# A change to a kernel

A Trainium2 kernel in Tile for eight cores. Each change is traced through the code before it is run; then its result is given, and at the end why.

## The reference

~~~python
import jax, jax.numpy as jnp
from jax import lax
import numpy as np
D_MODEL = 1024
BATCH = 1
SEQ = 2048
DEPTH = 1
N_MIXERS = 2
N_POOL_LAYERS = (DEPTH + N_MIXERS - 1) // N_MIXERS
N_LRU_LAYERS = DEPTH // N_MIXERS
N_META = 16
POOL_WINDOWS = (2, 4, 8, 16)
N_POOL_GROUPS = len(POOL_WINDOWS)
POOL_GROUP = D_MODEL // N_POOL_GROUPS
LRU_WIDTH = D_MODEL
LRU_HEADS = 4
LRU_HEAD_DIM = LRU_WIDTH // LRU_HEADS
LRU_C = 8.0
CONV_WIDTH = 4
CONV_LEFT = 1
N_DIRS = 2
N_EXPERTS = 16
CAPACITY_FACTOR = 2
D_EXPERT = 2048
RMS_EPS = 1e-6
kernel_name = "hybrid_pool_rglru_ec_moe_encoder"
def _rmsnorm(x, g):
    xf = x.astype(jnp.float32)
    y = xf * lax.rsqrt(jnp.mean(xf * xf, axis=-1, keepdims=True) + RMS_EPS)
    return (y * g.astype(jnp.float32)).astype(x.dtype)
def _pool_mixer(u, w, scale):
    B, T, _ = u.shape
    uf = u.astype(jnp.float32)
    cs = jnp.pad(jnp.cumsum(uf, axis=1), ((0, 0), (1, 0), (0, 0)))
    t = jnp.arange(T)
    outs = []
    for g, win in enumerate(POOL_WINDOWS):
        sl = slice(g * POOL_GROUP, (g + 1) * POOL_GROUP)
        lo = jnp.clip(t - win // 2, 0, T)
        hi = jnp.clip(t + win - win // 2, 0, T)
        cnt = (hi - lo).astype(jnp.float32)[:, None]
        csg = cs[..., sl]
        mean = (jnp.take(csg, hi, axis=1) - jnp.take(csg, lo, axis=1)) / cnt
        outs.append(mean - uf[..., sl])
    p = jnp.stack(outs, axis=2).astype(u.dtype)
    y = jnp.einsum('btgc,gcd->btgd', p, w).reshape(B, T, D_MODEL)
    return y * scale
def _lru_combine(left, right):
    a1, b1 = left
    a2, b2 = right
    return a1 * a2, a2 * b1 + b2
def _rglru_mixer(u, w_in, conv_w, conv_b, w_gates, b_gates, lam, w_out):
    B, T, _ = u.shape
    xy = jnp.einsum('btd,de->bte', u, w_in)
    xb, yb = jnp.split(xy, 2, axis=-1)
    xp = jnp.pad(xb, ((0, 0), (CONV_LEFT, CONV_WIDTH - 1 - CONV_LEFT), (0, 0)))
    xc = conv_b + sum(xp[:, k:k + T] * conv_w[k] for k in range(CONV_WIDTH))
    xh = xc.reshape(B, T, LRU_HEADS, LRU_HEAD_DIM)
    xf = xc.astype(jnp.float32)
    hs = []
    for d in range(N_DIRS):
        gl = jnp.einsum('bthi,ghij->gbthj', xh, w_gates[d]) + b_gates[d][:, None, None]
        gates = jax.nn.sigmoid(gl.astype(jnp.float32)).reshape(2, B, T, LRU_WIDTH)
        r, i = gates[0], gates[1]
        log_a = -LRU_C * r * jax.nn.softplus(-lam[d].astype(jnp.float32))
        a = jnp.exp(log_a)
        b = jnp.sqrt(-jnp.expm1(2.0 * log_a)) * (i * xf)
        _, h = lax.associative_scan(_lru_combine, (a, b), axis=1, reverse=(d == 1))
        hs.append(h)
    hsum = (hs[0] + hs[1]).astype(u.dtype)
    return jnp.einsum('bte,ed->btd', hsum * jax.nn.gelu(yb), w_out)
def _expert_choice_ffn(u, router_w, w_gate, w_up, w_down):
    B, T, D = u.shape
    cap = CAPACITY_FACTOR * T // N_EXPERTS
    logits = jnp.einsum('btd,de->bte', u, router_w).astype(jnp.float32)
    aff = jax.nn.softmax(logits, axis=-1)
    g, idx = lax.top_k(jnp.swapaxes(aff, 1, 2), cap)
    flat_idx = idx.reshape(B, N_EXPERTS * cap)
    xs = jax.vmap(lambda ub, ib: ub[ib])(u, flat_idx).reshape(B, N_EXPERTS, cap, D)
    hid = jax.nn.silu(jnp.einsum('becd,edf->becf', xs, w_gate)) * \
        jnp.einsum('becd,edf->becf', xs, w_up)
    ys = jnp.einsum('becf,efd->becd', hid, w_down) * g[..., None].astype(u.dtype)
    out = jax.vmap(lambda yb, ib: jnp.zeros((T, D), u.dtype).at[ib].add(yb))(
        ys.reshape(B, N_EXPERTS * cap, D), flat_idx)
    return out
def setup_float32(seed: int = 0) -> dict:
    key = jax.random.key(0)
    ks = jax.random.split(key, 20)
    f32 = jnp.float32
    nrm = lambda k, s: jax.random.normal(k, s, f32)
    R, H, hd = LRU_WIDTH, LRU_HEADS, LRU_HEAD_DIM
    a8 = jax.random.uniform(ks[12], (N_LRU_LAYERS, N_DIRS, R), f32, 0.9, 0.999)
    s = a8 ** (1.0 / LRU_C)
    lam = jnp.log(s) - jnp.log1p(-s)
    return {
        "x": nrm(ks[0], (BATCH, SEQ, D_MODEL)),
        "meta_tokens": nrm(ks[1], (N_META, D_MODEL)),
        "norm_mix": 1.0 + 0.02 * nrm(ks[2], (DEPTH, D_MODEL)),
        "norm_ffn": 1.0 + 0.02 * nrm(ks[3], (DEPTH, D_MODEL)),
        "norm_final": 1.0 + 0.02 * nrm(ks[4], (D_MODEL,)),
        "pool_w": nrm(ks[5], (N_POOL_LAYERS, N_POOL_GROUPS, POOL_GROUP, POOL_GROUP)) * POOL_GROUP ** -0.5,
        "pool_scale": 1.0 + 0.02 * nrm(ks[6], (N_POOL_LAYERS, D_MODEL)),
        "lru_w_in": nrm(ks[7], (N_LRU_LAYERS, D_MODEL, 2 * R)) * D_MODEL ** -0.5,
        "lru_conv_w": nrm(ks[8], (N_LRU_LAYERS, CONV_WIDTH, R)) * CONV_WIDTH ** -0.5,
        "lru_conv_b": 0.01 * nrm(ks[9], (N_LRU_LAYERS, R)),
        "lru_w_gates": nrm(ks[10], (N_LRU_LAYERS, N_DIRS, 2, H, hd, hd)) * hd ** -0.5,
        "lru_b_gates": 0.01 * nrm(ks[11], (N_LRU_LAYERS, N_DIRS, 2, H, hd)),
        "lru_lambda": lam,
        "lru_w_out": nrm(ks[13], (N_LRU_LAYERS, R, D_MODEL)) * R ** -0.5,
        "router_w": nrm(ks[14], (DEPTH, D_MODEL, N_EXPERTS)) * D_MODEL ** -0.5,
        "moe_w_gate": nrm(ks[15], (DEPTH, N_EXPERTS, D_MODEL, D_EXPERT)) * D_MODEL ** -0.5,
        "moe_w_up": nrm(ks[16], (DEPTH, N_EXPERTS, D_MODEL, D_EXPERT)) * D_MODEL ** -0.5,
        "moe_w_down": nrm(ks[17], (DEPTH, N_EXPERTS, D_EXPERT, D_MODEL)) * D_EXPERT ** -0.5,
    }
def reference_float32(x, meta_tokens, norm_mix, norm_ffn, norm_final, pool_w, pool_scale,
              lru_w_in, lru_conv_w, lru_conv_b, lru_w_gates, lru_b_gates, lru_lambda,
              lru_w_out, router_w, moe_w_gate, moe_w_up, moe_w_down):
    B = x.shape[0]
    meta = jnp.broadcast_to(meta_tokens.astype(x.dtype)[None], (B, N_META, D_MODEL))
    h = jnp.concatenate([meta, x], axis=1)
    for i in range(DEPTH):
        u = _rmsnorm(h, norm_mix[i])
        j = i // N_MIXERS
        if i % N_MIXERS == 0:
            h = h + _pool_mixer(u, pool_w[j], pool_scale[j])
        else:
            h = h + _rglru_mixer(u, lru_w_in[j], lru_conv_w[j], lru_conv_b[j],
                                 lru_w_gates[j], lru_b_gates[j], lru_lambda[j], lru_w_out[j])
        h = h + _expert_choice_ffn(_rmsnorm(h, norm_ffn[i]), router_w[i],
                                   moe_w_gate[i], moe_w_up[i], moe_w_down[i])
    h = _rmsnorm(h, norm_final)
    return h[:, N_META:]
_drawn_inputs = setup_float32
def setup_float32(seed=0):
    import zlib
    import numpy as np
    out = dict(_drawn_inputs(seed))
    spreads = {}
    factors = {'meta_tokens': 6.924,
     'norm_mix': 3.501,
     'norm_ffn': 4.969,
     'norm_final': 2.862,
     'pool_scale': 3.45}
    for name, (base, spread) in spreads.items():
        noise = np.random.default_rng([zlib.crc32(name.encode()), seed]).standard_normal(out[name].shape)
        drawn = base * np.exp(spread * noise) if base else spread * noise
        out[name] = __import__('jax').numpy.asarray(drawn.astype(out[name].dtype))
    for name, factor in factors.items():
        out[name] = (out[name] * factor).astype(out[name].dtype)
    return out
def setup_inputs():
    return {k: jnp.asarray(v).astype(jnp.bfloat16) for k, v in setup_float32(0).items()}
def reference(**inputs):
    out = reference_float32(**{k: v.astype(jnp.float32) for k, v in inputs.items()})
    return jax.tree.map(lambda v: v.astype(jnp.bfloat16), out)
~~~

## The kernel

This version passes the check below. Parts that the changes do not touch are left out, as marked.

~~~python
import numpy as np
import ml_dtypes
import concourse.bass as bass
import concourse.expressions as ex
from concourse import mybir
from concourse.replica_groups import CoreAddress, get_dma_mask_from_physical, logical_to_physical_core_id
ACT = mybir.ActivationFunctionType
ALU = mybir.AluOpType
F32, BF16, FP16, I32 = mybir.dt.float32, mybir.dt.bfloat16, mybir.dt.float16, mybir.dt.int32
AX = mybir.AxisListType
D, T, TL, CAP = 1024, 2064, 258, 258
KX = (112, 96, 96)
J0, J1 = (0, 59, 155), (120, 216, 258)
OFF = (0, 120, 277)
NB = 380
SEGS = ((0, 0, 120, True), (1, 59, 120, False), (1, 120, 216, True), (2, 155, 216, False), (2, 216, 258, True))
WINS = (2, 4, 8, 16)
GROUPS = [list(range(8))]
NPASS = 6
KEY_LO = -104.0
EPS = 1e-6
NRING, NPRE = 12, 5
NEARLY = 5
CH = (256, 256, 256, 256)
def input_shard_spec():
    c = ("core_a", "core_b", "hbm")
    return {
        "moe_w_gate": (None, c, None, None),
        "moe_w_up": (None, c, None, None),
        "moe_w_down": (None, c, None, None),
    }
def _band_table():
    tab = np.zeros((8, 112, 5, NB), np.float32)
    for r in range(8):
        s = min(max(258 * r - 24, 0), 1760)
        for k in range(3):
# ... lines 37 to 43 left out
            tab[r, :, 4, cols] = eq
            for g, w in enumerate(WINS):
                lo = np.clip(tout - w // 2, 0, T)
                hi = np.clip(tout + w - w // 2, 0, T)
                band = (tin[:, None] >= lo) & (tin[:, None] < hi)
                tab[r, :, g, cols] = band / (hi - lo).astype(np.float32)[None] - eq
    return tab.astype(ml_dtypes.bfloat16)
C_ID, C_JM, C_J1, C_TRI, C_IOTA, C_V, C_G1, C_GL, C_GW, C_J17, C_K, C_END = 0, 128, 144, 145, 231, 317, 365, 366, 383, 400, 401, 412
GRID = (-104.0, -60.0, -40.0, -28.0, -20.0, -15.0, -12.0, -10.0, -8.5, -7.2, -6.0, -5.0, -4.2, -3.5, -2.8, -2.0, -1.0, 0.5)
def _const_table():
    c = np.zeros((128, C_END), np.float32)
    c[:, C_ID:C_ID + 128] = np.eye(128)
# ... lines 56 to 74 left out
    c[:, C_K + 10] = (-j + 3) * f[5]
    return c
def kernel(tc, ins, outs):
    nc = tc.nc
    out = outs[0]
    band_d = nc.inline_tensor(_band_table().reshape(8, 112, 5 * NB), name="bandtab")
    const_d = nc.inline_tensor(_const_table(), name="consttab")
    pid = nc.sync.partition_id()
    s0 = ex.smin(ex.smax(pid * 258 - 24, 0), 1760)
    SYNC = mybir.DependencyInfo(mybir.DependencyClass.Sync, mybir.DependencyReason.DATA)
    def after(inst, *others):
        for o in others:
            tc.add_manual_dep(inst.ins, o.ins.name, SYNC, reason="order")
    NOSYNC = mybir.DependencyInfo(mybir.DependencyClass.NoSync, mybir.DependencyReason.DATA)
    def behind_of(inst, *others):
        for o in others:
            tc.add_manual_dep(inst.ins, o.ins.name, NOSYNC, reason="issue order")
    from contextlib import ExitStack
    with ExitStack() as es:
        dram = es.enter_context(tc.tile_pool(name="dram", bufs=1, space=bass.MemoryType.DRAM))
        cst = es.enter_context(tc.sbuf_pool(name="cst", bufs=1))
        wring = es.enter_context(tc.sbuf_pool(name="wring", bufs=NRING))
        sel = es.enter_context(tc.sbuf_pool(name="sel", bufs=1))
        big = es.enter_context(tc.sbuf_pool(name="big", bufs=1))
        big2 = es.enter_context(tc.sbuf_pool(name="big2", bufs=2))
        rot = es.enter_context(tc.sbuf_pool(name="rot", bufs=2))
        rot4 = es.enter_context(tc.sbuf_pool(name="rot4", bufs=4))
        psm = es.enter_context(tc.psum_pool(name="psm", bufs=4))
        pst = es.enter_context(tc.psum_pool(name="pst", bufs=2))
        pss = es.enter_context(tc.psum_pool(name="pss", bufs=2))
        def mmtile(name):
            return psm.tile([128, 512], F32, name=name, tag="mm")
        def smtile(name):
            return pss.tile([128, 512], F32, name=name, tag="sm")
        def ring(name):
            return wring.tile([128, 4128], BF16, name=name, tag="w")
        r0, r1, r2, r3, r4 = [ring(f"pre{i}") for i in range(NPRE)]
        H = r0[0:112, 0:3072].rearrange("p (k d) -> p k d", k=3)
        band = r1[0:112, 0:5 * NB].rearrange("p (g j) -> p g j", g=5)
        GS = r1[0:112, 5 * NB:9 * NB].rearrange("p (g j) -> p g j", g=4)
        h1T = r2[:, 0:2064].rearrange("p (c j) -> p c j", c=8)
        sqT = r2[:, 2064:4128].rearrange("p (c j) -> p c j", c=8)
        pT = r3[:, 0:2064].rearrange("p (c j) -> p c j", c=8)
        xT = r3[:, 2064:4128].rearrange("p (c j) -> p c j", c=8)
        scr = big.tile([128, 6144], BF16, name="scr", tag="scr")
        M1 = scr[0:86, 0:2064].rearrange("p (c m j) -> p c m j", m=86, j=2)
        def scratch(lo, parts, n):
            return scr[0:parts, lo:lo + 2 * n].bitcast(F32)
        onesb = cst.tile([128, 128], BF16, name="onesb")
        nc.vector.memset(onesb[:], 1.0)
        epst = cst.tile([128, 1], F32, name="epst")
        nc.vector.memset(epst[:], EPS)
        ssq = sel.tile([128, 3], F32, name="ssq")
        rstd = sel.tile([128, 3], F32, name="rstd")
        nc.vector.memset(ssq[:], 1024.0)
        nc.scalar.preload_act_table_set("natural_log_exp_and_others")
        g24 = cst.tile([24, 128], BF16, name="g24")
        nc.scalar.dma_start(out=H[96:112, 0, :], in_=ins["meta_tokens"][:, :])
        for k in range(3):
            nc.sync.dma_start(out=H[0:96, k, :], in_=ins["x"][0][bass.ds(s0 + 96 * k, 96), :])
        ct = cst.tile([128, C_END], F32, name="ct")
        nc.scalar.dma_start(out=ct[:], in_=const_d[:, :])
        nc.sync.dma_start(out=r1[0:112, 0:5 * NB], in_=band_d[bass.ds(pid, 1), :, :].rearrange("o p f -> (o p) f"))
        for i, nm in enumerate(("norm_mix", "norm_ffn", "pool_scale")):
            nc.gpsimd.dma_start(out=g24[8 * i:8 * i + 8, :], in_=ins[nm][0].rearrange("(k p) -> k p", p=128))
        rw = cst.tile([128, 8, 16], BF16, name="rw")
        nc.gpsimd.dma_start(out=rw[:], in_=ins["router_w"][0].rearrange("(k p) e -> p k e", p=128))
        wp = r4[:, 0:2048].rearrange("p (c d) -> p c d", c=8)
        last_load = nc.sync.dma_start(out=wp, in_=ins["pool_w"][0].rearrange("g (c p) d -> p (g c) d", p=128))
        gfb = cst.tile([128, D], BF16, name="gfb")
        nc.sync.dma_start(out=gfb[:], in_=ins["norm_final"][:].rearrange("(o d) -> o d", o=1).broadcast_to([128, D]))
        pw = mmtile("pw")
        for _ in range(54):
            nc.tensor.matmul(pw[:, 0:128], lhsT=onesb[:], rhs=onesb[:], start=True, stop=True)
        nload = [0]
        late = []
        def load_w(e):
            wg, wu, wd = [], [], []
            def one(nm, src, shape_k, lst):
                t = ring(nm)
                tv = t[:, 0:4096].rearrange("p (k f) -> p k f", k=shape_k)
                dm = nc.sync.dma_start(out=tv, in_=src)
                nload[0] += 1
                if nload[0] > NEARLY:
                    after(dm, *late)
                lst.append(tv)
            for fc in range(4):
                for nm, lst in (("moe_w_gate", wg), ("moe_w_up", wu)):
                    one(f"{nm}{e}{fc}", ins[nm][0, e].rearrange("(k p) f -> p k f", p=128)[:, :, fc * 512:(fc + 1) * 512], 8, lst)
                    yield
            for fc in range(4):
                one(f"wd{e}{fc}", ins["moe_w_down"][0, e].rearrange("(k p) d -> p k d", p=128)[:, fc * 4:(fc + 1) * 4, :], 4, wd)
                yield
            W.append((wg, wu, wd))
        W = []
        lw0 = load_w(0)
        for _ in range(NEARLY):
            next(lw0)
        junk, junk2 = r0[:, 3072:4096], r2[:, 0:1024]
        nc.scalar.activation(out=junk[0:112, :], in_=H[0:112, 0, :], func=ACT.Square, accum_out=ssq[0:112, 0:1])
        nc.vector.scalar_tensor_tensor(out=junk2[0:96, :], in0=H[0:96, 1, :], scalar=1.0, in1=H[0:96, 1, :], op0=ALU.mult, op1=ALU.mult, accum_out=ssq[0:96, 1:2])
        nc.scalar.activation(out=junk[0:96, 0:640], in_=H[0:96, 2, 0:640], func=ACT.Square, accum_out=ssq[0:96, 2:3])
        ssx = sel.tile([128, 1], F32, name="ssx")
        nc.vector.scalar_tensor_tensor(out=junk2[0:96, 0:384], in0=H[0:96, 2, 640:1024], scalar=1.0, in1=H[0:96, 2, 640:1024], op0=ALU.mult, op1=ALU.mult, accum_out=ssx[0:96, :])
        ssq_i = nc.vector.tensor_tensor(out=ssq[0:96, 2:3], in0=ssq[0:96, 2:3], in1=ssx[0:96, :], op=ALU.add)
        nc.scalar.activation(out=rstd[:], in_=ssq[:], func=ACT.Ln, scale=1.0 / D, bias=epst[:])
        nc.scalar.activation(out=rstd[:], in_=rstd[:], func=ACT.Exp, scale=-0.5)
        for k in range(3):
            cs = slice(OFF[k], OFF[k] + J1[k] - J0[k])
            nc.vector.tensor_scalar(out=GS[0:KX[k], :, cs], in0=band[0:KX[k], 0:4, cs], scalar1=rstd[0:KX[k], k:k + 1], scalar2=None, op0=ALU.mult)
        identb = cst.tile([128, 128], BF16, name="identb")
        nc.vector.tensor_copy(out=identb[:], in_=ct[:, C_ID:C_ID + 128])
        identf = ct[:, C_ID:C_ID + 128]
        gT = pst.tile([128, 24], BF16, name="gT", tag="tr")
        nc.tensor.transpose(gT[:], g24[:], identb[0:24, 0:24])
        gcol = cst.tile([128, 24], F32, name="gcol")
        after(nc.vector.tensor_copy(out=gcol[:], in_=gT[:]), ssq_i)
        rwg = cst.tile([128, 8, 17], BF16, name="rwg")
        nc.gpsimd.memset(rwg[:], 0.0)
        nc.gpsimd.tensor_tensor(out=rwg[:, :, 0:16], in0=rw[:], in1=gcol[:, 8:16].unsqueeze(2).broadcast_to([128, 8, 16]), op=ALU.mult)
        sq17 = cst.tile([128, 17], BF16, name="sq17")
        nc.gpsimd.memset(sq17[:], 0.0)
        nc.gpsimd.memset(sq17[:, 16:17], 1.0)
        jmh = cst.tile([128, 16], FP16, name="jmh")
        nc.gpsimd.tensor_copy(out=jmh[:], in_=ct[:, C_JM:C_JM + 16])
        onesh = cst.tile([128, 128], FP16, name="onesh")
        nc.gpsimd.memset(onesh[:], 1.0)
        triM = cst.tile([128, 86], BF16, name="triM")
        nc.gpsimd.tensor_copy(out=triM[:], in_=ct[:, C_TRI:C_TRI + 86])
        iotaX = cst.tile([86, 86, 2], BF16, name="iotaX")
        nc.gpsimd.tensor_copy(out=iotaX[:], in_=ct[0:86, C_IOTA:C_IOTA + 86].unsqueeze(2).broadcast_to([86, 86, 2]))
        zrow = cst.tile([128, 688], BF16, name="zrow")
        nc.gpsimd.memset(zrow[:], 0.0)
        def banded(ps, dt, rhs):
            for k, a, b, st in SEGS:
                o = OFF[k] - J0[k]
                nc.tensor.matmul(ps[:, a:b], lhsT=H[0:KX[k], k, dt * 128:(dt + 1) * 128], rhs=rhs[0:KX[k], o + a:o + b], start=st, stop=True, skip_group_check=True)
        for c in range(8):
            ps = mmtile("psx")
            banded(ps, c, band[:, 4, :])
            if c % 2:
                nc.scalar.copy(out=xT[:, c, :], in_=ps[:, 0:TL])
            else:
                nc.vector.tensor_copy(out=xT[:, c, :], in_=ps[:, 0:TL])
        for c in range(8):
            ps = mmtile("psp")
            banded(ps, c, GS[:, c // 2, :])
            if c % 2:
                nc.scalar.activation(out=pT[:, c, :], in_=ps[:, 0:TL], func=ACT.Copy, scale=gcol[:, c:c + 1])
            else:
                nc.vector.tensor_scalar(out=pT[:, c, :], in0=ps[:, 0:TL], scalar1=gcol[:, c:c + 1], scalar2=None, op0=ALU.mult)
        plT = smtile("plT")
        def logit_part(dt):
            nc.tensor.matmul(plT[0:17, 0:TL], lhsT=rwg[:, dt, :], rhs=h1T[:, dt, :], start=(dt == 0), stop=False)
            nc.tensor.matmul(plT[0:17, 0:TL], lhsT=sq17[:], rhs=sqT[:, dt, :], start=False, stop=(dt == 7))
        with tc.manual_schedule(engines={mybir.EngineType.PE}):
            for dt in range(8):
                ps = mmtile("psh")
                g = dt // 2
                for c in range(2):
                    nc.tensor.matmul(ps[:, 0:TL], lhsT=wp[:, g * 2 + c, (dt % 2) * 128:(dt % 2 + 1) * 128], rhs=pT[:, g * 2 + c, :], start=(c == 0), stop=(c == 1))
                nc.vector.scalar_tensor_tensor(out=h1T[:, dt, :], in0=ps[:, 0:TL], scalar=gcol[:, 16 + dt:17 + dt], in1=xT[:, dt, :], op0=ALU.mult, op1=ALU.add)
                nc.scalar.activation(out=sqT[:, dt, :], in_=h1T[:, dt, :], func=ACT.Square)
                if dt >= 3:
                    logit_part(dt - 3)
            for dt in range(5, 8):
                logit_part(dt)
        lgT = scratch(2064, 17, TL)
        lgT_i = nc.vector.tensor_copy(out=lgT, in_=plT[0:17, 0:TL])
        plq = smtile("plq")
        for a in range(3):
            nc.tensor.transpose(plq[0:86, a * 17:(a + 1) * 17], lgT.rearrange("e (t a) -> e a t", a=3)[:, a, :], identf[0:17, 0:17])
        lg = plq[0:86, 0:51].rearrange("p (a e) -> p a e", e=17)
        rs2 = sel.tile([86, 3], F32, name="rs2")
        nc.scalar.activation(out=rs2[:], in_=lg[:, :, 16], func=ACT.Ln, scale=1.0 / D, bias=epst[0:86, :])
        nc.scalar.activation(out=rs2[:], in_=rs2[:], func=ACT.Exp, scale=-0.5)
        mx = sel.tile([86, 3], F32, name="mx")
        nc.vector.reduce_max(mx[:], lg[:, :, 0:16], axis=AX.X)
        z = sel.tile([86, 3, 16], F32, name="z")
        nc.vector.tensor_tensor(out=z[:], in0=lg[:, :, 0:16], in1=mx[:].unsqueeze(2).broadcast_to([86, 3, 16]), op=ALU.subtract)
        nc.vector.tensor_tensor(out=z[:], in0=z[:], in1=rs2[:].unsqueeze(2).broadcast_to([86, 3, 16]), op=ALU.mult)
        ez = sel.tile([86, 3, 16], F32, name="ez")
        nc.scalar.activation(out=ez[:], in_=z[:], func=ACT.Exp)
        se = sel.tile([86, 3], F32, name="se")
        nc.vector.reduce_sum(se[:], ez[:], axis=AX.X)
        lse_i = nc.scalar.activation(out=se[:], in_=se[:], func=ACT.Ln)
        allk = []
        for i in range(2):
            krep = scratch(2580 + 768 * i, 86, 384).rearrange("p (a s j) -> p a s j", a=3, s=8)
            nc.vector.tensor_tensor(out=krep, in0=z[:].rearrange("p a (s e) -> p a s e", e=2)[:, :, :, i].unsqueeze(3).broadcast_to([86, 3, 8, 16]),
                                    in1=se[:].unsqueeze(2).unsqueeze(3).broadcast_to([86, 3, 8, 16]), op=ALU.subtract)
            pr = smtile("pr")
            for a in range(3):
                nc.tensor.transpose(pr[:, a * 86:(a + 1) * 86], krep[:, a].rearrange("p s j -> p (s j)"), identf[0:86, 0:86])
            krs = scratch(4116 + 516 * i, 128, TL)
            krs_i = nc.vector.tensor_scalar(out=krs, in0=pr[:, 0:TL], scalar1=KEY_LO, scalar2=None, op0=ALU.max)
            ak = sel.tile([128, TL], F32, name=f"allk{i}")
            with tc.collective(replica_groups=GROUPS, shared_outs=[ak[:]], sems=1) as cc:
                (rcv,) = cc.sems
                inc = cc.remote_dma_broadcast_einops(ak[:], krs, remote_sem=rcv, rearrange="R (S j) f -> S (R j) f", sizes={"j": 16})
                cc.wait_inc(rcv, inc, acquire=[ak[:]])
            allk.append(ak)
        hb = big.tile([86, 3, D], BF16, name="hb")
        ux = big.tile([86, 2, 3, D], BF16, name="ux", tag="ux")
        u2 = ux[:, 0]
        h1T3 = h1T.rearrange("p k (t a) -> p k a t", a=3)
        pth = []
        for a in range(3):
            pt = psm.tile([86, D], BF16, name="pth", tag="mm")
            for dt in range(8):
                after(nc.tensor.transpose(pt[:, dt * 128:(dt + 1) * 128], h1T3[:, dt, a, :], identb[:]), lgT_i)
            u2_i = nc.scalar.activation(out=u2[:, a, :], in_=pt[:], func=ACT.Copy, scale=rs2[:, a:a + 1])
            after(u2_i, lse_i)
            pth.append(pt)
        for a in range(3):
            behind_of(nc.scalar.copy(out=hb[:, a, :], in_=pth[a][:]), u2_i)
        ag = dram.tile([T, D], BF16, name="ag")
        with tc.collective(replica_groups=GROUPS, shared_outs=[ag[:]], sems=1) as cc:
            (rcv,) = cc.sems
            inc = cc.remote_dma_broadcast_einops(ag[:].rearrange("(q a) d -> q (a d)", a=3), u2.rearrange("p a d -> p (a d)"), remote_sem=rcv, repeat="R p f -> S (R p) f")
            cc.wait_inc(rcv, inc, acquire=[ag[:]])
        def prep(i, behind=()):
            ak = allk[i]
            pk = smtile("pk")
            for a in range(3):
                behind_of(nc.tensor.transpose(pk[0:86, a * 128:(a + 1) * 128], ak[:, a * 86:(a + 1) * 86], identf), *behind)
            kt = sel.tile([86, 8, 3], F32, name=f"kt{i}")
            behind_of(nc.vector.tensor_copy(out=kt[:].rearrange("p r a -> p a r"), in_=pk[0:86, 0:384].rearrange("p (a r j) -> p a r j", a=3, j=16)[:, :, :, 0]), *behind)
            gt = sel.tile([86, 24], F32, name=f"gt{i}")
            nc.scalar.activation(out=gt[:], in_=kt[:].rearrange("p r a -> p (r a)"), func=ACT.Exp)
            R = sel.tile([86, 24, 4, 4], BF16, name=f"R{i}")
            nc.gpsimd.memset(R[:, :, 3, :], 0.0)
            nc.gpsimd.tensor_copy(out=R[:, :, 0, 0:2], in_=ct[0:86, C_V:C_V + 48].rearrange("p (c v) -> p c v", v=2))
            nc.gpsimd.tensor_copy(out=R[:, :, 0, 2], in_=gt[:])
            nc.gpsimd.tensor_tensor(out=R[:, :, 0, 3], in0=gt[:], in1=R[:, :, 0, 2], op=ALU.subtract)
            return kt, R
        def warm(n, inst):
            wt = mmtile("wt")
            for _ in range(n):
                behind_of(nc.tensor.matmul(wt[:, 0:128], lhsT=onesb[:], rhs=onesb[:], start=True, stop=True), inst)
        def topk(i, behind=()):
            ak = allk[i]
            thr = ct[:, C_G1:C_G1 + 1]
            idx = base = K = None
            for n in range(NPASS):
                cnt = rot.tile([128, 1], F32, name="cnt")
                jk = rot.tile([128, TL], BF16, name="jk")
                first = nc.vector.tensor_scalar(out=jk[:], in0=ak[:], scalar1=thr, scalar2=None, op0=ALU.is_ge, op1=ALU.add, accum_out=cnt[:])
                if n == 0:
                    after(first, *behind)
                r16 = rot.tile([128, 16], FP16, name="r16")
                r16_i = nc.vector.tensor_tensor(out=r16[:], in0=jmh[:], in1=cnt[:].broadcast_to([128, 16]), op=ALU.mult)
                pc = smtile("pc")
                pc_i = nc.tensor.matmul(pc[:, 0:16], lhsT=onesh[:], rhs=r16[:], start=True, stop=True)
                if i == 0 and n in (1, 3):
                    prepped.append(prep(len(prepped), (pc_i,)))
                if n == 1:
                    K = sel.tile([128, 11], F32, name=f"K{i}")
                    behind_of(nc.vector.tensor_scalar(out=K[:], in0=ct[:, C_K:C_K + 11], scalar1=w0[:], scalar2=None, op0=ALU.mult), r16_i)
                if 1 <= n < NPASS - 1:
                    base = rot.tile([128, 1], F32, name="base")
                    behind_of(nc.vector.tensor_tensor(out=base[:], in0=thr, in1=K[:, 4 + n:5 + n], op=ALU.add), r16_i)
                elif n == NPASS - 1:
                    bb = sel.tile([128, 2], F32, name=f"bb{i}")
                    behind_of(nc.vector.tensor_tensor(out=bb[:], in0=K[:, 9:11], in1=thr.broadcast_to([128, 2]), op=ALU.add), r16_i)
                idx = rot.tile([128, 1], F32, name="idx")
                j16 = rot.tile([128, 17], F32, name="j16")
                nc.vector.tensor_scalar(out=j16[:, 0:16], in0=pc[:, 0:16], scalar1=CAP - 0.5, scalar2=None, op0=ALU.is_ge, op1=ALU.add, accum_out=idx[:])
                t1 = rot.tile([128, 1], F32, name="thr")
                if n == 0:
                    iot = ct[:, C_IOTA:C_IOTA + 17]
                    w0 = sel.tile([128, 1], F32, name=f"w0{i}")
                    nc.vector.scalar_tensor_tensor(out=j16[:], in0=iot, scalar=idx[:], in1=ct[:, C_GW:C_GW + 17], op0=ALU.is_equal, op1=ALU.mult, accum_out=w0[:])
                    lo = sel.tile([128, 1], F32, name=f"lo{i}")
                    nc.vector.scalar_tensor_tensor(out=j16[:], in0=iot, scalar=idx[:], in1=ct[:, C_GL:C_GL + 17], op0=ALU.is_equal, op1=ALU.mult, accum_out=lo[:])
                    nc.vector.scalar_tensor_tensor(out=t1[:], in0=ct[:, C_J17:C_J17 + 1], scalar=w0[:], in1=lo[:], op0=ALU.mult, op1=ALU.add)
                elif n < NPASS - 1:
                    nc.vector.scalar_tensor_tensor(out=t1[:], in0=idx[:], scalar=K[:, n - 1:n], in1=base[:], op0=ALU.mult, op1=ALU.add)
                thr = t1[:]
            if i == 0:
                warm(14, pc_i)
            lohi = sel.tile([128, 2], F32, name=f"lohi{i}")
            nc.vector.scalar_tensor_tensor(out=lohi[:], in0=idx[:].broadcast_to([128, 2]), scalar=K[:, NPASS - 2:NPASS - 1], in1=bb[:], op0=ALU.mult, op1=ALU.add)
            lo, hi = lohi[:, 0:1], lohi[:, 1:2]
            kt, R = prepped[i]
            mk = sel.tile([86, 16, 3], F32, name=f"mk{i}")
            nc.vector.tensor_scalar(out=mk[:, 0:8, :], in0=kt[:], scalar1=hi[0:86], scalar2=None, op0=ALU.is_ge)
            nc.vector.scalar_tensor_tensor(out=mk[:, 8:16, :], in0=kt[:], scalar=lo[0:86], in1=mk[:, 0:8, :], op0=ALU.is_ge, op1=ALU.subtract)
            rs = sel.tile([86, 16], F32, name=f"rs{i}")
            nc.vector.reduce_sum(rs[:], mk[:], axis=AX.X)
            rsb = sel.tile([86, 2, 16], BF16, name=f"rsb{i}")
            nc.vector.tensor_copy(out=rsb[:, 1, :], in_=rs[:])
            nc.vector.tensor_tensor_scan(rsb[:, 0, :], onesb[0:86, 0:16], rs[:], 0.0, ALU.mult, ALU.add)
            pp = smtile("pp")
            nc.tensor.matmul(pp[0:86, 0:16], lhsT=triM[0:86, :], rhs=rsb[:, 1, :], start=True, stop=False)
            pp_i = nc.tensor.matmul(pp[0:86, 0:16], lhsT=onesb[0:86, 0:86], rhs=rsb[:, 0, :], start=False, stop=True)
            if i == 0:
                warm(24, pp_i)
            lp = sel.tile([86, 16, 3], F32, name=f"lp{i}")
# ... lines 374 to 378 left out
            pos = sel.tile([86, 24], F32, name=f"pos{i}")
            nc.vector.scalar_tensor_tensor(out=pos[:], in0=lp[:, 0:8, :].rearrange("p r a -> p (r a)"), scalar=-1.0, in1=lp[:, 8:16, :].rearrange("p r a -> p (r a)"), op0=ALU.add, op1=ALU.add)
            qoh = sel.tile([86, 3, 24], BF16, name=f"qoh{i}")
# ... lines 382 to 384 left out
            m24 = sel.tile([86, 24], BF16, name=f"m24{i}")
# ... lines 386 to 396 left out
            xv = sel.tile([86, 3, 4], F32, name=f"xv{i}")
            xs4 = sel.tile([86, 16], F32, name=f"xs4{i}")
            nc.vector.tensor_copy(out=xs4[:], in_=px[0:86, 0:16])
            nc.vector.tensor_tensor(out=xv[:].rearrange("p q v -> p (q v)"), in0=xs4[:, 0:12], in1=xs4[:, 4:16], op=ALU.subtract)
            tki = sel.tile([86, 3], I32, name=f"tki{i}")
            tki_i = nc.vector.scalar_tensor_tensor(out=tki[:], in0=xv[:, :, 0], scalar=16.0, in1=xv[:, :, 1], op0=ALU.mult, op1=ALU.add)
            gate = sel.tile([86, 3], F32, name=f"gate{i}")
# ... lines 404 to 409 left out
        def transposed(xg, behind=()):
            xsT = rot.tile([128, 8, TL], BF16, name="xsT")
            def evict(dt, src):
                if dt % 2:
                    nc.scalar.activation(out=xsT[:, dt, :], in_=src, func=ACT.Copy, scale=gcol[:, 8 + dt:9 + dt])
                else:
                    nc.vector.tensor_scalar(out=xsT[:, dt, :], in0=src, scalar1=gcol[:, 8 + dt:9 + dt], scalar2=None, op0=ALU.mult)
            if not behind:
                pts = [psm.tile([128, 2, TL], BF16, name="pt2", tag="mm") for _ in range(4)]
# ... lines 419 to 424 left out
            for dt in range(8):
                pt = pst.tile([128, TL], BF16, name="pt", tag="tr")
# ... lines 427 to 430 left out
        dense = [dram.tile([T, w], BF16, name=f"dense{c}") for c, w in enumerate(CH)]
        zeroed = []
        def zero_dense(behind):
            for c, w in enumerate(CH):
                flat = dense[c][:].rearrange("t d -> (t d)")
                n = T * w // 128
                src = zrow[:, 0:n // 6].unsqueeze(1).broadcast_to([128, 6, n // 6])
                zi = nc.sync.dma_start(out=flat.rearrange("(p s f) -> p s f", p=128, s=6), in_=src)
                after(zi, *behind)
                zeroed.append(zi)
        acc = big.tile([86, 3, D], F32, name="acc")
        fsc = sel.tile([86, len(CH), 3], F32, name="fsc")
        scattered = {}
        def expert(i, xsT, tki, gate):
            wg, wu, wd = W[i]
            hid = big.tile([128, 16, TL], BF16, name="hid")
            for f in range(16):
# ... lines 448 to 453 left out
                sg = rot.tile([128, TL], F32, name="sg")
# ... lines 455 to 459 left out
            if i == 1:
                rvs.extend([big2.tile([86, 8, 768], BF16, name="rv"), big2.tile([86, 8, 768], BF16, name="rv"),
                            big.tile([86, 8, 768], BF16, name="rvx", tag="ux"), big.tile([86, 8, 768], BF16, name="rvs", tag="scr")])
                ccx = xstack.enter_context(tc.collective(replica_groups=GROUPS, shared_outs=[t[:] for t in rvs], sems=4))
            def finish_block():
                ysT, ys, dl, c, w, d0 = pending.pop(0)
                pt = pst.tile([128, 3, 128], BF16, name="ptb", tag="tr")
                for q in range(3):
                    nc.tensor.transpose(pt[0:86, q, :], ysT[:, q * 86:(q + 1) * 86], identb[:])
                nc.vector.tensor_tensor(out=ys[:, :, dl * 128:(dl + 1) * 128], in0=pt[0:86], in1=gate[:].unsqueeze(2).broadcast_to([86, 3, 128]), op=ALU.mult)
                if (dl + 1) * 128 == w:
                    chunk_out(i, c, w, d0, ys, tki, ccx)
            for c, w in enumerate(CH):
                ys = rot4.tile([86, 3, w], BF16, name="ys")
                for dl in range(w // 128):
                    dt = d0 // 128 + dl
                    py = mmtile("py")
                    for f in range(16):
                        nc.tensor.matmul(py[:, 0:TL], lhsT=wd[f // 4][:, f % 4, dt * 128:(dt + 1) * 128], rhs=hid[:, f, :], start=(f == 0), stop=(f == 15))
                    ysT = rot.tile([128, TL], BF16, name="ysT")
# ... lines 480 to 485 left out
            xstack.close()
        def chunk_out(i, c, w, d0, ys, tki, ccx):
                dn = dense[c]
                mine = []
# ... lines 490 to 502 left out
                after(ccx.last_trigger, *mine)
                ccx.wait_inc(ccx.sems[c], inc, acquire=[rvs[c][:]])
                tails.append((c, w, d0, rvs[c]))
                sends.append(ccx.last_trigger)
        tails, sends, rvs = [], [], []
        def combine(c, w, d0, rv):
# ... lines 509 to 526 left out
                jf = rot.tile([86, 256], BF16, name="jf")
# ... lines 528 to 539 left out
        for _ in lw0:
# ... lines 541 to 543 left out
        xg1, tki1, gate1, _, gi1 = topk(1, behind=(marks[0],))
        late += gi1
        zero_dense(gi1)
        for _ in load_w(1):
            pass
        for _ in range(15):
# ... lines 550 to 557 left out
        fs = sel.tile([86, 3], F32, name="fs")
# ... lines 559 to 569 left out
        with tc.collective(replica_groups=GROUPS, shared_outs=fa, sems=6) as cc:
            for arm in tc.SwitchCoreId([mybir.EngineType.Pool], n=128):
# ... lines 572 to 577 left out
                if rank == 0:
# ... lines 579 to 582 left out
                    for n in range(6):
                        cc.wait_inc(cc.sems[n], total, acquire=[fa[n]])
        with tc.If(pid == 0):
            for n, (a, h) in enumerate(pieces):
# ... lines 587 to 592 left out
~~~

## The check

Each version is built for the chip and then run in the instruction-level simulator with its race detector on. The run must end, and the outputs must be finite and agree with the reference within bounds. A version can fail by a data race, a semaphore race, a deadlock, NaN or inf, wrong values, a read of memory that it has not written, or a refusal by the build. The simulator fills memory that was never written with NaN and refuses most reads of bytes that still belong to an earlier tile. Tile gives a tile its slot at its first write; tiles of one tag take their slots in the order in which the code first writes them, while other ready work may be reordered; a deadlock over slots is found when the kernel is built.

## Change 1, to the kernel above

~~~diff
--- before.py
+++ after.py
@@ -13,14 +13,14 @@
 J0, J1 = (0, 59, 155), (120, 216, 258)
 OFF = (0, 120, 277)
 NB = 380
-SEGS = ((0, 0, 120, True), (1, 59, 120, False), (1, 120, 216, True), (2, 155, 216, False), (2, 216, 258, True))
+SEGS = ((0, 0, 120), (1, 59, 120), (1, 120, 216), (2, 155, 216), (2, 216, 258))
 WINS = (2, 4, 8, 16)
 GROUPS = [list(range(8))]
 NPASS = 6
 KEY_LO = -104.0
 EPS = 1e-6
 NRING, NPRE = 12, 5
-NEARLY = 5
+NEARLY = 3
 CH = (256, 256, 256, 256)
 def input_shard_spec():
     c = ("core_a", "core_b", "hbm")
@@ -106,6 +106,8 @@
             return psm.tile([128, 512], F32, name=name, tag="mm")
         def smtile(name):
             return pss.tile([128, 512], F32, name=name, tag="sm")
+        def trtile(name):
+            return pst.tile([128, 512], F32, name=name, tag="tr")
         def ring(name):
             return wring.tile([128, 4128], BF16, name=name, tag="w")
         r0, r1, r2, r3, r4 = [ring(f"pre{i}") for i in range(NPRE)]
@@ -115,7 +117,7 @@
         h1T = r2[:, 0:2064].rearrange("p (c j) -> p c j", c=8)
         sqT = r2[:, 2064:4128].rearrange("p (c j) -> p c j", c=8)
         pT = r3[:, 0:2064].rearrange("p (c j) -> p c j", c=8)
-        xT = r3[:, 2064:4128].rearrange("p (c j) -> p c j", c=8)
+        psb = r3[:, 2064:2064 + D]
         scr = big.tile([128, 6144], BF16, name="scr", tag="scr")
         M1 = scr[0:86, 0:2064].rearrange("p (c m j) -> p c m j", m=86, j=2)
         def scratch(lo, parts, n):
@@ -128,23 +130,24 @@
         rstd = sel.tile([128, 3], F32, name="rstd")
         nc.vector.memset(ssq[:], 1024.0)
         nc.scalar.preload_act_table_set("natural_log_exp_and_others")
-        g24 = cst.tile([24, 128], BF16, name="g24")
+        g16 = cst.tile([16, 128], BF16, name="g16")
         nc.scalar.dma_start(out=H[96:112, 0, :], in_=ins["meta_tokens"][:, :])
+        for i, nm in enumerate(("norm_mix", "norm_ffn")):
+            nc.scalar.dma_start(out=g16[8 * i:8 * i + 8, :], in_=ins[nm][0].rearrange("(k p) -> k p", p=128))
         for k in range(3):
             nc.sync.dma_start(out=H[0:96, k, :], in_=ins["x"][0][bass.ds(s0 + 96 * k, 96), :])
         ct = cst.tile([128, C_END], F32, name="ct")
-        nc.scalar.dma_start(out=ct[:], in_=const_d[:, :])
+        nc.sync.dma_start(out=ct[:], in_=const_d[:, :])
         nc.sync.dma_start(out=r1[0:112, 0:5 * NB], in_=band_d[bass.ds(pid, 1), :, :].rearrange("o p f -> (o p) f"))
-        for i, nm in enumerate(("norm_mix", "norm_ffn", "pool_scale")):
-            nc.gpsimd.dma_start(out=g24[8 * i:8 * i + 8, :], in_=ins[nm][0].rearrange("(k p) -> k p", p=128))
         rw = cst.tile([128, 8, 16], BF16, name="rw")
         nc.gpsimd.dma_start(out=rw[:], in_=ins["router_w"][0].rearrange("(k p) e -> p k e", p=128))
+        nc.sync.dma_start(out=psb, in_=ins["pool_scale"][0].rearrange("(o d) -> o d", o=1).broadcast_to([128, D]))
         wp = r4[:, 0:2048].rearrange("p (c d) -> p c d", c=8)
-        last_load = nc.sync.dma_start(out=wp, in_=ins["pool_w"][0].rearrange("g (c p) d -> p (g c) d", p=128))
+        for hh in range(2):
+            nc.sync.dma_start(out=wp[:, 4 * hh:4 * hh + 4, :], in_=ins["pool_w"][0, 2 * hh:2 * hh + 2].rearrange("g (c p) d -> p (g c) d", p=128))
         gfb = cst.tile([128, D], BF16, name="gfb")
-        nc.sync.dma_start(out=gfb[:], in_=ins["norm_final"][:].rearrange("(o d) -> o d", o=1).broadcast_to([128, D]))
         pw = mmtile("pw")
-        for _ in range(54):
+        for _ in range(68):
             nc.tensor.matmul(pw[:, 0:128], lhsT=onesb[:], rhs=onesb[:], start=True, stop=True)
         nload = [0]
         late = []
@@ -170,6 +173,7 @@
         lw0 = load_w(0)
         for _ in range(NEARLY):
             next(lw0)
+        nc.sync.dma_start(out=gfb[:], in_=ins["norm_final"][:].rearrange("(o d) -> o d", o=1).broadcast_to([128, D]))
         junk, junk2 = r0[:, 3072:4096], r2[:, 0:1024]
         nc.scalar.activation(out=junk[0:112, :], in_=H[0:112, 0, :], func=ACT.Square, accum_out=ssq[0:112, 0:1])
         nc.vector.scalar_tensor_tensor(out=junk2[0:96, :], in0=H[0:96, 1, :], scalar=1.0, in1=H[0:96, 1, :], op0=ALU.mult, op1=ALU.mult, accum_out=ssq[0:96, 1:2])
@@ -185,10 +189,13 @@
         identb = cst.tile([128, 128], BF16, name="identb")
         nc.vector.tensor_copy(out=identb[:], in_=ct[:, C_ID:C_ID + 128])
         identf = ct[:, C_ID:C_ID + 128]
-        gT = pst.tile([128, 24], BF16, name="gT", tag="tr")
-        nc.tensor.transpose(gT[:], g24[:], identb[0:24, 0:24])
-        gcol = cst.tile([128, 24], F32, name="gcol")
+        gT = pst.tile([128, 16], BF16, name="gT", tag="tr")
+        nc.tensor.transpose(gT[:], g16[:], identb[0:16, 0:16])
+        gcol = cst.tile([128, 16], F32, name="gcol")
         after(nc.vector.tensor_copy(out=gcol[:], in_=gT[:]), ssq_i)
+        for g in range(4):
+            eng = nc.vector if g < 2 else nc.gpsimd
+            eng.tensor_tensor(out=wp[:, 2 * g:2 * g + 2, :], in0=wp[:, 2 * g:2 * g + 2, :], in1=psb[:, g * 256:(g + 1) * 256].unsqueeze(1).broadcast_to([128, 2, 256]), op=ALU.mult)
         rwg = cst.tile([128, 8, 17], BF16, name="rwg")
         nc.gpsimd.memset(rwg[:], 0.0)
         nc.gpsimd.tensor_tensor(out=rwg[:, :, 0:16], in0=rw[:], in1=gcol[:, 8:16].unsqueeze(2).broadcast_to([128, 8, 16]), op=ALU.mult)
@@ -206,38 +213,51 @@
         zrow = cst.tile([128, 688], BF16, name="zrow")
         nc.gpsimd.memset(zrow[:], 0.0)
         def banded(ps, dt, rhs):
-            for k, a, b, st in SEGS:
+            for k, a, b in SEGS:
                 o = OFF[k] - J0[k]
-                nc.tensor.matmul(ps[:, a:b], lhsT=H[0:KX[k], k, dt * 128:(dt + 1) * 128], rhs=rhs[0:KX[k], o + a:o + b], start=st, stop=True, skip_group_check=True)
-        for c in range(8):
-            ps = mmtile("psx")
-            banded(ps, c, band[:, 4, :])
-            if c % 2:
-                nc.scalar.copy(out=xT[:, c, :], in_=ps[:, 0:TL])
-            else:
-                nc.vector.tensor_copy(out=xT[:, c, :], in_=ps[:, 0:TL])
-        for c in range(8):
-            ps = mmtile("psp")
+                nc.tensor.matmul(ps[:, a:b], lhsT=H[0:KX[k], k, dt * 128:(dt + 1) * 128], rhs=rhs[0:KX[k], o + a:o + b], start=(a == 0), stop=True, skip_group_check=True)
+        psh = {}
+        def identity(dt):
+            psh[dt] = mmtile("psh")
+            banded(psh[dt], dt, band[:, 4, :])
+        def pooled(c):
+            ps = (smtile if c % 2 else trtile)("psp")
             banded(ps, c, GS[:, c // 2, :])
-            if c % 2:
+            if c % 4:
                 nc.scalar.activation(out=pT[:, c, :], in_=ps[:, 0:TL], func=ACT.Copy, scale=gcol[:, c:c + 1])
             else:
                 nc.vector.tensor_scalar(out=pT[:, c, :], in0=ps[:, 0:TL], scalar1=gcol[:, c:c + 1], scalar2=None, op0=ALU.mult)
-        plT = smtile("plT")
+        def mixed(dt):
+            ps, g = psh.pop(dt), dt // 2
+            for c in range(2):
+                nc.tensor.matmul(ps[:, 0:TL], lhsT=wp[:, g * 2 + c, (dt % 2) * 128:(dt % 2 + 1) * 128], rhs=pT[:, g * 2 + c, :], start=False, stop=(c == 1), skip_group_check=True)
+            nc.scalar.copy(out=h1T[:, dt, :], in_=ps[:, 0:TL])
+            nc.vector.tensor_tensor(out=sqT[:, dt, :], in0=h1T[:, dt, :], in1=h1T[:, dt, :], op=ALU.mult)
         def logit_part(dt):
             nc.tensor.matmul(plT[0:17, 0:TL], lhsT=rwg[:, dt, :], rhs=h1T[:, dt, :], start=(dt == 0), stop=False)
             nc.tensor.matmul(plT[0:17, 0:TL], lhsT=sq17[:], rhs=sqT[:, dt, :], start=False, stop=(dt == 7))
         with tc.manual_schedule(engines={mybir.EngineType.PE}):
-            for dt in range(8):
-                ps = mmtile("psh")
-                g = dt // 2
-                for c in range(2):
-                    nc.tensor.matmul(ps[:, 0:TL], lhsT=wp[:, g * 2 + c, (dt % 2) * 128:(dt % 2 + 1) * 128], rhs=pT[:, g * 2 + c, :], start=(c == 0), stop=(c == 1))
-                nc.vector.scalar_tensor_tensor(out=h1T[:, dt, :], in0=ps[:, 0:TL], scalar=gcol[:, 16 + dt:17 + dt], in1=xT[:, dt, :], op0=ALU.mult, op1=ALU.add)
-                nc.scalar.activation(out=sqT[:, dt, :], in_=h1T[:, dt, :], func=ACT.Square)
-                if dt >= 3:
-                    logit_part(dt - 3)
-            for dt in range(5, 8):
+            for dt in range(4):
+                identity(dt)
+            for c in range(4):
+                pooled(c)
+            for dt in range(0, 4, 2):
+                mixed(dt)
+                mixed(dt + 1)
+                identity(dt + 4)
+                identity(dt + 5)
+                pooled(dt + 4)
+                pooled(dt + 5)
+            plT = smtile("plT")
+            logit_part(0)
+            logit_part(1)
+            mixed(4)
+            mixed(5)
+            logit_part(2)
+            logit_part(3)
+            mixed(6)
+            mixed(7)
+            for dt in range(4, 8):
                 logit_part(dt)
         lgT = scratch(2064, 17, TL)
         lgT_i = nc.vector.tensor_copy(out=lgT, in_=plT[0:17, 0:TL])
@@ -258,7 +278,10 @@
         se = sel.tile([86, 3], F32, name="se")
         nc.vector.reduce_sum(se[:], ez[:], axis=AX.X)
         lse_i = nc.scalar.activation(out=se[:], in_=se[:], func=ACT.Ln)
-        allk = []
+        allk = [sel.tile([128, TL], F32, name=f"allk{i}") for i in range(2)]
+        ag = dram.tile([T, D], BF16, name="ag")
+        xk = ExitStack()
+        cc0 = xk.enter_context(tc.collective(replica_groups=GROUPS, shared_outs=[allk[0][:], allk[1][:], ag[:]], sems=3))
         for i in range(2):
             krep = scratch(2580 + 768 * i, 86, 384).rearrange("p (a s j) -> p a s j", a=3, s=8)
             nc.vector.tensor_tensor(out=krep, in0=z[:].rearrange("p a (s e) -> p a s e", e=2)[:, :, :, i].unsqueeze(3).broadcast_to([86, 3, 8, 16]),
@@ -268,12 +291,8 @@
                 nc.tensor.transpose(pr[:, a * 86:(a + 1) * 86], krep[:, a].rearrange("p s j -> p (s j)"), identf[0:86, 0:86])
             krs = scratch(4116 + 516 * i, 128, TL)
             krs_i = nc.vector.tensor_scalar(out=krs, in0=pr[:, 0:TL], scalar1=KEY_LO, scalar2=None, op0=ALU.max)
-            ak = sel.tile([128, TL], F32, name=f"allk{i}")
-            with tc.collective(replica_groups=GROUPS, shared_outs=[ak[:]], sems=1) as cc:
-                (rcv,) = cc.sems
-                inc = cc.remote_dma_broadcast_einops(ak[:], krs, remote_sem=rcv, rearrange="R (S j) f -> S (R j) f", sizes={"j": 16})
-                cc.wait_inc(rcv, inc, acquire=[ak[:]])
-            allk.append(ak)
+            inc = cc0.remote_dma_broadcast_einops(allk[i][:], krs, remote_sem=cc0.sems[i], rearrange="R (S j) f -> S (R j) f", sizes={"j": 16})
+            cc0.wait_inc(cc0.sems[i], inc, acquire=[allk[i][:]])
         hb = big.tile([86, 3, D], BF16, name="hb")
         ux = big.tile([86, 2, 3, D], BF16, name="ux", tag="ux")
         u2 = ux[:, 0]
@@ -288,11 +307,10 @@
             pth.append(pt)
         for a in range(3):
             behind_of(nc.scalar.copy(out=hb[:, a, :], in_=pth[a][:]), u2_i)
-        ag = dram.tile([T, D], BF16, name="ag")
-        with tc.collective(replica_groups=GROUPS, shared_outs=[ag[:]], sems=1) as cc:
-            (rcv,) = cc.sems
-            inc = cc.remote_dma_broadcast_einops(ag[:].rearrange("(q a) d -> q (a d)", a=3), u2.rearrange("p a d -> p (a d)"), remote_sem=rcv, repeat="R p f -> S (R p) f")
-            cc.wait_inc(rcv, inc, acquire=[ag[:]])
+        inc = cc0.remote_dma_broadcast_einops(ag[:].rearrange("(q a) d -> q (a d)", a=3), u2.rearrange("p a d -> p (a d)"), remote_sem=cc0.sems[2], repeat="R p f -> S (R p) f")
+        cc0.wait_inc(cc0.sems[2], inc, acquire=[ag[:]])
+        rows_sent = cc0.last_trigger
+        xk.close()
         def prep(i, behind=()):
             ak = allk[i]
             pk = smtile("pk")
@@ -305,7 +323,7 @@
             R = sel.tile([86, 24, 4, 4], BF16, name=f"R{i}")
             nc.gpsimd.memset(R[:, :, 3, :], 0.0)
             nc.gpsimd.tensor_copy(out=R[:, :, 0, 0:2], in_=ct[0:86, C_V:C_V + 48].rearrange("p (c v) -> p c v", v=2))
-            nc.gpsimd.tensor_copy(out=R[:, :, 0, 2], in_=gt[:])
+            behind_of(nc.gpsimd.tensor_copy(out=R[:, :, 0, 2], in_=gt[:]), rows_sent)
             nc.gpsimd.tensor_tensor(out=R[:, :, 0, 3], in0=gt[:], in1=R[:, :, 0, 2], op=ALU.subtract)
             return kt, R
         def warm(n, inst):
~~~

### Trace

**Step 1. The hunks.**
- `SEGS` loses its flag; `NEARLY` goes from 5 to 3.
- `trtile` adds a [128, 512] F32 tile under tag `tr` (`pst`, 2 slots).
- `xT` goes; `psb = r3[:, 2064:3088]` takes its place.
- `g24` becomes `g16`, loaded on the ACT queue; `ct` moves to SP; `psb` is loaded on SP; `wp` loads in two halves; 68 warm matmuls replace 54; `gfb` loads after the early weights.
- `gT`/`gcol` have 16 columns; `wp` is multiplied by `psb`, DVE for g 0-1 and Pool for g 2-3.
- `banded` starts only at `a == 0`. `identity`, `pooled` and `mixed` share tags `mm`, `tr`, `sm` in one manual PE order.
- One collective `cc0` with 3 semaphores covers `allk0`, `allk1` and `ag`.
- `prep` puts one Pool copy behind `rows_sent`.

**Step 2. Written bits in `identity`.** Does the lone start leave every column right? The segments run (0, 0:120), (1, 59:120), (1, 120:216), (2, 155:216), (2, 216:258). The first has M=128 and start=True. The Trainium skill's PSUM page says this clears the bits of the whole 2 KiB bank over the quadrants written, so all four. Columns 0-119 are written and their bits set; 59-119 add; 120-215 find clear bits and overwrite; 155-215 add; 216-257 overwrite. All 258 columns end with set bits and correct sums. With the old flags, the start at 120 would have cleared the bits of 0-119.

**Step 3. `mixed` on top.** Its two matmuls use `start=False` over 0:258, where every bit is set, so both add. Could another start clear these bits in between? `mmtile` is [128, 512] F32, 2048 bytes, one whole bank. `pooled` writes `tr` or `sm` banks, and `plT` is an `sm` tile. No other start lands in a live `psh` bank. `skip_group_check=True` is on both parts of the sum, and the sum is identity plus pool term.

**Step 4. Slots in the manual PE order.** There are 4 `mm` slots. `pw` holds one until its 68 matmuls end, with no reader; `psh0..3` then fill four.
- `tr`: `gT`, psp0, psp2. psp2 needs `gT` released, which the `gcol` copy does. `gT` is first written before psp0 and needs only `g16` and `identb`.
- `sm`: psp1, psp3.
- First trip, dt=0: `mixed(0)` and `mixed(1)` need pT 0 and 1 and two halves of `wp`, none of which waits on later PE work. `identity(4)` and `identity(5)` follow, after the ACT copies empty psh0 and psh1. `pooled(4)` and `pooled(5)` reuse the slots of psp0 and psp1.
- Last trip, dt=2: psh2 and psh3 drain, and psh6, psh7, psp6, psp7 take slots.
- `plT` needs the slot of psp5, emptied by ACT.

Every slot wait points to PE work earlier in the order. Banks: 4 + 2 + 2 = 8, the PSUM total. No cycle.

**Step 5. `logit_part` order.** `plT` is bound before the first call, so the closure is filled. dt runs 0, 1, then 2, 3, then 4 to 7; h1T/sqT for 0-3 come from `mixed(0..3)`, and 4-7 from mixed 4-7 before the last loop. Start falls on dt 0 and stop on dt 7, whose `sqT` matmul is last.

**Step 6. Folding `pool_scale` into `wp`.** Is the channel right? `wp[p, 2g+c, d]` is output d of group g, multiplied by `psb[g*256+d]`. `mixed(dt)` takes columns `(dt%2)*128` of group dt//2, so its channel is `dt*128 + j`; for dt=5, g=2, column 128+j, psb index 640+j. That matches the old `gcol[:, 16+dt]`. The product is rounded once more to bf16, of the same order as the rounding of `pT` and `h1T` already present. Routing ties may shift slightly; values stay near.

**Step 7. Writers before readers.** `psb` is filled on all 128 partitions, 1024 columns, inside r3's 4128. It is disjoint from `pT` at 0:2064. `wp` half hh covers planes 4hh to 4hh+3, groups 2hh and 2hh+1, so both halves are written before the multiplies, an order Tile makes from the overlapping accesses. Pool touches only SBUF there. `g16` rows 0-7 and 8-15 are filled; `gcol` is read at columns 0-15 only in the printed lines. Its old readers at 16 and above, and those of `xT`, are removed. No printed line uses `last_load`.

**Step 8. `junk2` and `h1T`.** `junk2 = r2[:, 0:1024]` overlaps h1T planes 0-3. The ACT copy into h1T now follows DVE writes on another engine; Tile tracks this write after write. `sqT` by DVE reads h1T after the ACT copy, with both inputs at partition 0, so the quadrant hang condition is absent.

**Step 9. Weight ring.** First writes run r0, r1, r3, r4, three weight tiles, r2: 8 of 12 slots. The nine remaining loads of expert 0 take the four free slots and then wait for pre tiles. r0 and r1 free after the banded matmuls, r3 and r4 after `mixed`, r2 after the row transposes. None of these consumers needs a later weight tile. `nload > NEARLY` still gates loads only on the content of `late`.

**Step 10. The merged collective.** Can one wait be met by another broadcast? `sems[0]`, `sems[1]`, `sems[2]` each get one broadcast and one `wait_inc` with its own `inc`, and each acquires its own buffer. Could the cores wait on each other? Every core triggers broadcast 0 before its wait 0, and likewise for 1 and 2. `krs` and `u2` depend on local work only (`z`, `se`, `h1T`), so no send needs data received later. `allk` and `ag` are read only in `prep` and later, after the acquires. A collective kept open over other compute is also the shape of `ccx`, with four semaphores. Its source regions in `scr` do not change: 4116 + 2*516 = 5148, below 6144.

**Step 11. `rows_sent`.** It is taken after the third broadcast. The edge is NoSync from a trigger that depends on `u2`, `rs2` and `lse_i`; none of them depends on `prep`. The data `gt` still reaches the copy through its ordinary dependency. No cycle forms.

**Step 12. Left out.** Parts of `topk`, `transposed`, `expert`, `chunk_out` and `combine` are not printed, so their use of `gcol` or `tr` tiles cannot be checked further.

**Step 13. Forecast.** The riskiest new access is the accumulation of `mixed` onto the identity matmuls; `start=(a == 0)`, with one bank per `psh`, closes it. The second is slot order under the manual schedule, which step 4 closes. The merged collective keeps separate semaphores. No fault was found, so the version is expected to pass, with residual doubt over the extra rounding and the collective's unseen internals.

Verdict before the run: it passes the check (chance of passing: 83 in 100).

### Result

The version passed the check.

## Why change 1 passed

A near version gave wrong values:

~~~text
AssertionError: relative error 1.780657e-01 > 2e-2
assert 0.1780657291818873 < 0.02
~~~

From that version to this one:

~~~diff
--- before.py
+++ after.py
@@ -14,5 +14,5 @@
 OFF = (0, 120, 277)
 NB = 380
-SEGS = ((0, 0, 120, True), (1, 59, 120, False), (1, 120, 216, True), (2, 155, 216, False), (2, 216, 258, True))
+SEGS = ((0, 0, 120), (1, 59, 120), (1, 120, 216), (2, 155, 216), (2, 216, 258))
 WINS = (2, 4, 8, 16)
 GROUPS = [list(range(8))]
@@ -214,7 +214,7 @@
         nc.gpsimd.memset(zrow[:], 0.0)
         def banded(ps, dt, rhs):
-            for k, a, b, st in SEGS:
+            for k, a, b in SEGS:
                 o = OFF[k] - J0[k]
-                nc.tensor.matmul(ps[:, a:b], lhsT=H[0:KX[k], k, dt * 128:(dt + 1) * 128], rhs=rhs[0:KX[k], o + a:o + b], start=st, stop=True, skip_group_check=True)
+                nc.tensor.matmul(ps[:, a:b], lhsT=H[0:KX[k], k, dt * 128:(dt + 1) * 128], rhs=rhs[0:KX[k], o + a:o + b], start=(a == 0), stop=True, skip_group_check=True)
         psh = {}
         def identity(dt):
~~~

The most fragile place is `mixed`, which sums two `wp` matmuls with `start=False` onto the identity segments in the same `psh` bank. That works only if all 258 columns still carry set written bits. The deciding rule, from the Trainium skill's PSUM page, is that a start clears the bits (not the data) of the whole 2 KiB bank over the quadrants written; a later matmul without it overwrites where the bit is clear.

`start=(a == 0)` gives one start per bank: 0:120 clears, the rest set or add, and `mixed` adds everywhere.

The near version kept the `True` flags at 120 and 216. The start at 120 clears the bits of 0-119, and the one at 216 clears those of 120-215. Only 216-257 stay set, so the first `mixed` matmul overwrites columns 0-215 and the residual is lost there. The message gives only `1.780657e-01 > 2e-2`, finite and wrong. The two versions differ only in these flags, so this cause is close to pinned; the per-column loss is inferred, not run.

The same flags stood in the kernel before the change. There `psx` and `psp` were copied out before anything accumulated on them, and each segment's add followed its own start, so cleared bits of finished columns did no harm.

The trace in hindsight. Steps 2 and 3 decided it: the lone start, then `mixed` onto set bits. The near version's error confirms the clearing rule in the simulator.

Step 4 says `mixed(0)` needs "two halves of `wp`"; it reads planes 0 and 1, which lie in the half `hh` = 0. The slot walk stands.

Step 10 says every core "triggers broadcast 0 before its wait 0"; `wait_inc` runs no wait there, and later reads and writes of the acquired buffers wait. Its conclusion stands.

The result settles the doubts over extra rounding, slot order and the merged collective for the check. Step 12 rested on left-out lines, and step 10 on collective internals; chip behaviour is not run.

To carry over. When a matmul without start is added onto a PSUM bank filled in column segments, check that only the first segment's matmul starts; a later start clears the written bits of the finished columns too, and the added matmul overwrites them.
